# A change to a kernel

A Trainium2 kernel in Tile. Each change is traced through the code before it is run; then its result is given, and at the end why.

## The inputs

From the reference program:

~~~python
D_MODEL = 1024
BATCH = 1
SEQ = 2048
DEPTH = 1
D_CONV = 1024
CONV_WIDTH = 31
RWKV_HEAD = 64
RWKV_HEADS = D_MODEL // RWKV_HEAD
D_RWKV = RWKV_HEADS * RWKV_HEAD
DECAY_LORA = 64
AAA_LORA = 64
TS_WIDTH = 3 * D_RWKV + DECAY_LORA + AAA_LORA
SPLITS = (D_CONV, 2 * D_CONV, 3 * D_CONV, 3 * D_CONV + TS_WIDTH, 3 * D_CONV + TS_WIDTH + D_RWKV, 3 * D_CONV + TS_WIDTH + D_RWKV + D_MODEL)
D_IN = 3 * D_CONV + TS_WIDTH + D_RWKV + 2 * D_MODEL
RWKV_SPLITS = (D_RWKV, 2 * D_RWKV, 3 * D_RWKV, 3 * D_RWKV + DECAY_LORA)
RMS_EPS = 1e-6
LN_EPS = 1e-5
GN_EPS = 64e-5
L2_EPS = 1e-12
kernel_name = 'hybrid_conformer_conv_rwkv7_adaln'
_drawn_inputs = setup_inputs
def setup_inputs(seed: int = 0) -> dict:
    key = jax.random.key(seed)
    ks = jax.random.split(key, 24)
    f32 = jnp.float32
    nrm = lambda k, shape, s: jax.random.normal(k, shape, f32) * s
    L = DEPTH
    return {
        'x': nrm(ks[0], (BATCH, SEQ, D_MODEL), 1.0),
        'c': nrm(ks[1], (BATCH, D_MODEL), 1.0),
        'ada_w': nrm(ks[2], (L, D_MODEL, 3 * D_MODEL), 0.5 * D_MODEL ** -0.5),
        'ada_b': nrm(ks[3], (L, 3 * D_MODEL), 0.01),
        'norm_g': 1.0 + nrm(ks[4], (L, D_MODEL), 0.1),
        'w_in': nrm(ks[5], (L, D_MODEL, D_IN), D_MODEL ** -0.5),
        'conv_k': nrm(ks[6], (L, CONV_WIDTH, D_CONV), CONV_WIDTH ** -0.5),
        'conv_b': nrm(ks[7], (L, D_CONV), 0.01),
        'conv_ln_g': 1.0 + nrm(ks[8], (L, D_CONV), 0.1),
        'conv_ln_b': nrm(ks[9], (L, D_CONV), 0.01),
        'w_conv_out': nrm(ks[10], (L, D_CONV, D_MODEL), D_CONV ** -0.5),
        'rwkv_mu': jax.random.uniform(ks[11], (L, TS_WIDTH), f32, 0.0, 1.0),
        'rwkv_w0': jax.random.uniform(ks[12], (L, D_RWKV), f32, -6.0, -1.0),
        'rwkv_w2': nrm(ks[13], (L, DECAY_LORA, D_RWKV), 0.1 * DECAY_LORA ** -0.5),
        'rwkv_a0': nrm(ks[14], (L, D_RWKV), 0.1),
        'rwkv_a2': nrm(ks[15], (L, AAA_LORA, D_RWKV), 0.5 * AAA_LORA ** -0.5),
        'rwkv_k_k': 0.85 + nrm(ks[16], (L, D_RWKV), 0.05),
        'rwkv_k_a': 1.0 + nrm(ks[17], (L, D_RWKV), 0.05),
        'rwkv_r_k': nrm(ks[18], (L, RWKV_HEADS, RWKV_HEAD), 0.1),
        'rwkv_gn_g': 1.0 + nrm(ks[19], (L, D_RWKV), 0.1),
        'rwkv_gn_b': nrm(ks[20], (L, D_RWKV), 0.01),
        'w_rwkv_out': nrm(ks[21], (L, D_RWKV, D_MODEL), D_RWKV ** -0.5),
        'w_out': nrm(ks[22], (L, D_MODEL, D_MODEL), D_MODEL ** -0.5),
        'final_g': 1.0 + nrm(ks[23], (D_MODEL,), 0.1),
    }
def setup_inputs(seed=0):
    import zlib
    import numpy as np
    out = dict(_drawn_inputs(seed))
    spreads = {}
    factors = {'ada_b': 8.0,
     'conv_b': 8.0,
     'conv_ln_g': 7.354,
     'conv_ln_b': 64.0,
     'rwkv_w2': 8.0,
     'rwkv_a0': 8.0,
     'rwkv_k_k': 5.188,
     'rwkv_k_a': 5.671,
     'rwkv_gn_g': 5.049,
     'rwkv_gn_b': 64.0}
    for name, (base, spread) in spreads.items():
        noise = np.random.default_rng([zlib.crc32(name.encode()), seed]).standard_normal(out[name].shape)
        drawn = base * np.exp(spread * noise) if base else spread * noise
        out[name] = __import__('jax').numpy.asarray(drawn.astype(out[name].dtype))
    for name, factor in factors.items():
        out[name] = (out[name] * factor).astype(out[name].dtype)
    return out
~~~

## The kernel

This version passes the check below. Parts that the changes do not touch are left out, as marked.

~~~python
import math
from contextlib import ExitStack, nullcontext
import concourse.bass as bass
import concourse.tile as tile
from concourse import mybir
from concourse.masks import make_identity
from concourse._compat import with_exitstack
F32 = mybir.dt.float32
F32R = mybir.dt.float32r
I32 = mybir.dt.int32
AF = mybir.ActivationFunctionType
ALU = mybir.AluOpType
AX = mybir.AxisListType
PSUM = bass.MemoryType.PSUM
DRAM = bass.MemoryType.DRAM
P = 128
D = 1024
KT = D // P
TB = 512
NTT = TB // P
CH = 64
NCH = TB // CH
# ... lines 23 to 25 left out
RMS_EPS, LN_EPS, GN_EPS, L2_EPS = 1e-6, 1e-5, 64e-5, 1e-12
BKB, T2B, OCB = 1, 2, 2
KRB, TKB, ASB = 4, 4, 4
# ... lines 29 to 47 left out
LAST = ("c0 10 20 c1 21 11 22 c2 23", "c3 12 24 c4 25 13 26 c5 27", "c6 14 30 c7 31 15 32 33 34 35",
        "16 36 37 40 41 17 42 43 44 45 46 47")
DMA_RATE = 405e3
FIRST = 5
FIRST_LAST = 1
HLAST = 9
# ... lines 54 to 61 stand in the diff
        ("rwkv_mu", 25), ("rwkv_w0", 8), ("rwkv_a0", 8), ("rwkv_k_k", 8), ("rwkv_k_a", 8),
        ("rwkv_gn_g", 8), ("rwkv_gn_b", 8), ("rwkv_r_k", 8)]
VOFF, _o = {}, 0
for _n, _w in VECS:
    VOFF[_n] = (_o, _w)
    _o += _w
NV = _o
@with_exitstack
def hybrid_block(ctx: ExitStack, tc: tile.TileContext, x, vecs, convk, w2a2, final_g, ada, w_in, w_co, w_ro, w_o, crow, out,
                 seq=2048, groups=(0, 1, 2, 3), phase2=True, dbg=None):
    NB = seq // TB
    lag = [LAG]
    now, tasks, kind, chains = [0.0], [], [None], [0]
    vt = {n: 0.0 for n in ("DVE", "ACT", "POOL", "SP", "DMA")}
    ready, used, tags = {}, {}, {}
    def size(ap):
        return math.prod(ap.shape[1:])
    cells_ = {}
    def key(ap):
        n = ap.tensor.name
        return f"{n}.{ap.offset % cells_[n] // TB}" if n in cells_ else n
    port = {"DVE": [], "POOL": []}
    def space(ap):
        return str(getattr(ap.tensor, "space", bass.MemoryType.DRAM)).rsplit(".", 1)[-1]
    def in_psum(ap):
        return space(ap) == bass.MemoryType.PSUM
    def on_chip(ap):
        return space(ap) != bass.MemoryType.DRAM
# ... lines 90 to 98 stand in the diff
            if len(free_) >= n:
                t = max(t, free_[n - 1])
            past.append(k_)
            del past[:-3 * n]
        if name == "PE":
            if op == "transpose":
                part, c = False, 0.11
            else:
                K_, M_, N_ = ins[0].shape[0], size(ins[0]), size(ins[1])
                part = K_ <= 64 or M_ <= 64
                c = max(N_, 64) / 600 * (0.27 if M_ <= 64 and K_ <= 64 else 0.53 if part else 1.04)
                if ins[1].dtype == F32R:
# ... lines 111 to 113 left out
            now[0] = t + c
            end = now[0] + 0.165
        elif name == "SP":
            t = max(t, lanes[0])
            vt["SP"] = t + 0.45 + (0.2 if k_[:2] in ("dT", "La", "dn") else 0.0)
            vt["DMA"] = max(vt["DMA"], t) + SLOW.get(k_[:2], size(out) * out.shape[0] * 4 / DMA_RATE)
            end = vt["DMA"] + (LOAD if on_chip(out) else STORE)
            lanes.append(end)
            del lanes[0]
        else:
            n_ = max([size(out)] + [size(a) for a in ins[:1]])
            cols = sum(size(a) == 1 for a in ins[1:])
            sb = [a for a in wide if on_chip(a) and not in_psum(a)]
            if name == "ACT":
                c = (0.163 if in_psum(ins[0]) else 0.2) + 0.824e-3 * n_ + 0.1 * cols
            elif name == "DVE":
# ... lines 130 to 152 left out
        ready[k_] = max(ready.get(k_, 0.0), end)
# ... lines 154 to 176 left out
    for e_, n_ in (("vector", "DVE"), ("scalar", "ACT"), ("gpsimd", "POOL"), ("sync", "SP"), ("tensor", "PE")):
        setattr(nc, e_, Lane(getattr(tc.nc, e_), n_))
    class Task:
        def __init__(self, gen, rank):
# ... lines 181 to 183 left out
            tasks.sort(key=lambda t: t.rank)
    def poll():
        go = True
        while go:
            go = False
            for t in tasks:
                w = t.when()
                if w is not None and w <= now[0]:
# ... lines 192 to 198 left out
    def until(pred):
        poll()
        while not pred():
            ws = [w for w in (t.when() for t in tasks) if w is not None and w > now[0]]
            assert ws, "no task can go on"
            now[0] = min(ws)
            poll()
    def drain(*ts):
        until(lambda: all(t.done for t in ts))
    def after(us):
        at = now[0] + us
        return lambda: at
    def ok(*aps):
        ks = [key(a) for a in aps]
        return lambda: max(ready[q] for q in ks)
    def idle(name, us):
        return lambda: vt[name] - us
    def when(f):
        return lambda: 0.0 if f() else None
    def bank(tag, n=1):
        def f():
            for t_, past in tags.items():
                if t_.startswith(tag + "_"):
                    free_ = sorted((max(ready.get(q, 0.0), used.get(q, 0.0)) for q in past), reverse=True)
                    m = BANKS[tag] - n
                    return free_[m] if len(free_) > m else 0.0
            return 0.0
        return f
    def both(*ws):
        def f():
            r = [w() for w in ws]
            return None if None in r else max(r)
        return f
    def burst(*ws):
        w = both(*ws)
        def f():
            r = w()
            if r is None:
                return r
            return r + lag[0]
        return f
    def joining(*ws):
        w = both(*ws)
        def f():
            r = w()
            return r if r is None else r + lag[0] + (JOIN if chains[0] and not kind[0] else 0.0)
        return f
    class Ring:
        def __init__(self, n, make):
            self.free, self.make = [0.0] * n, make
        def room(self, n=1, keep=0):
            return lambda: sorted(self.free)[n - 1] if len(self.free) >= n + keep else None
        def take(self, name):
            self.free.remove(min(self.free))
            return self.make(name)
        def give(self, *ts):
            for t in ts:
                self.free.append(max(ready.get(key(t), 0.0), used.get(key(t), 0.0)))
    class Slots(Ring):
        def room(self, n=1, keep=0):
            return Ring.room(self, n)
        def __init__(self, slots):
            self.free, self.slots, self.held = [0.0] * len(slots), list(slots), {}
        def take(self, name):
            self.free.remove(min(self.free))
            slot = self.slots.pop(0)
            t = slot(name)
            self.held[key(t)] = slot
            return t
        def give(self, *ts):
            Ring.give(self, *ts)
            self.slots.extend(self.held.pop(key(t)) for t in ts)
    dbg = dbg or {}
    EN = ENT = {0: nc.gpsimd, 1: nc.vector}
    cst = ctx.enter_context(tc.tile_pool(name="cst", bufs=1))
    whl = ctx.enter_context(tc.tile_pool(name="whl", bufs=2))
    dp = ctx.enter_context(tc.tile_pool(name="dp", bufs=1, space=DRAM))
    xT_dram = [dp.tile([P, KT, TB], F32, name=f"xT{b}", tag=f"xT{b}") for b in range(NB)]
    def scratch(n):
        return [[dp.tile([P, TB], F32, name=f"{n}{b}_{j}", tag=f"{n}{b}_{j}") for j in range(KT)] for b in range(NB)]
# ... lines 279 to 282 left out
    grow_d = dp.tile([D], F32, name="grow_d", tag="grow_d")
    ident = cst.tile([P, P], F32, name="ident")
    make_identity(tc.nc, ident)
    v = cst.tile([P, NV], F32, name="v")
    def vc(name, j=None):
        o, w = VOFF[name]
        return v[:, o:o + w] if j is None else v[:, o + j:o + j + 1]
    g_col = cst.tile([P, KT], F32, name="g_col")
    hgate_col = cst.tile([P, KT], F32, name="hgate_col")
    shift_col = cst.tile([P, KT], F32, name="shift_col")
    ones = cst.tile([P, P], F32, name="ones")
    nc.vector.memset(ones, 1.0 / D)
    def rsteps(y, x_, t, eng=None):
        eng = eng or nc.vector
        eng.tensor_scalar(out=y.bitcast(I32), in0=x_.bitcast(I32), scalar1=-0.5, scalar2=float(0x5F3759DF),
                          op0=ALU.mult, op1=ALU.add)
        for _ in range(3):
            yield
            eng.tensor_tensor(out=t, in0=y, in1=y, op=ALU.mult)
            yield
            eng.scalar_tensor_tensor(out=t, in0=t, scalar=-0.5, in1=x_, op0=ALU.mult, op1=ALU.mult)
            yield
            eng.scalar_tensor_tensor(out=y, in0=t, scalar=1.5, in1=y, op0=ALU.add, op1=ALU.mult)
    def rsqrt(y, x_, pool, eng, t=None):
        if t is None:
# ... lines 308 to 313 stand in the diff
    msplit = [MS]
    kept = {}
    wk = {}
    def slices(t_):
        cells_[t_.tensor.name] = math.prod(t_.shape[1:])
        t_ = flat(t_) if len(t_.shape) == 3 else t_
        return [t_[:, n * TB:n * TB + TB] for n in range(t_.shape[1] // TB)]
    def used_up(*ts):
        return lambda: max(max(ready.get(key(t), 0.0), used.get(key(t), 0.0)) for t in ts)
    wlow = {}
    class Cells(Ring):
        def __init__(self, *aps):
            self.cells = []
            self.add(*aps)
        def add(self, *aps):
            for ap in aps:
                ready.setdefault(key(ap), now[0])
                self.cells.append((max(ready[key(ap)], used.get(key(ap), 0.0)), ap))
        give = add
        def room(self, n=1):
            return lambda: sorted(c_[0] for c_ in self.cells)[n - 1] if len(self.cells) >= n else None
        def take(self):
            n = min(range(len(self.cells)), key=lambda i: self.cells[i][0])
            return self.cells.pop(n)[1]
# ... lines 338 to 340 left out
    def quick():
        pool = not wide[0] and max(now[0], vt["POOL"]) <= max(now[0], vt["DVE"]) + POOLW
        return nc.gpsimd if pool else nc.vector
    def some():
        return lambda: (vt["DVE"] if wide[0] else min(vt["POOL"], vt["DVE"])) - AHEAD
    def combos(mat, u):
# ... lines 347 to 349 left out
        def kept_(i, n):
            return dp.tile([P, TB], F32R if n == "wl" else F32, name=f"{n}_{mat}{i}_{u}", tag=f"{n}_{mat}{i}_{u}")
# ... lines 352 to 388 left out
        if gr is not None:
# ... lines 390 to 406 left out
    def mm3k(ps, w, a, k, only=None):
# ... lines 408 to 410 left out
        for t, (ww, aa) in enumerate(((whi, ahi), (whi, alo), (wlo, ahi))):
            for q in range(ms if only in (None, t) else 0):
                qs = slice(q * NS, q * NS + NS)
                nc.tensor.matmul(ps[:, qs], ww[:, k, :], aa[k][:, qs], start=(k == 0 and t == 0 and q == 0),
                                 stop=(k == KT - 1 and t == 2 and q == ms - 1), skip_group_check=ms > 1)
    khook = [None]
    def mm3(ps, w, a):
        for k in range(KT):
            until(lambda: len(a[1]) > k)
            for t in range(3):
                mm3k(ps, w, a, k, t)
                if t < 2:
                    poll()
            if khook[0]:
                khook[0](k)
# ... lines 426 to 432 stand in the diff
            if len(self.src) == 3:
                yield when(lambda: all(l_.here or len(l_.src) == 3 for l_ in loads))
                yield both(wr.room(1), when(lambda: self.src in wk))
                while len(raws.all) < NRAW:
                    raws.all.extend(slices(wr.take("w_raw").bitcast(F32)))
                    raws.add(*raws.all[-2:])
                    yield wr.room(1)
                yield both(wr.room(1), raws.room())
                raw, t_ = raws.take(), wr.take("w_c")
                slot_ = wr.held.pop(key(t_))
                hi, lo = self.hl = slices(t_)
                wr.held[key(hi)] = slot_
                nc.sync.dma_start(raw, wk[self.src])
                back = wlow.get(self.src)
                if back is not None:
                    nc.sync.dma_start(lo.bitcast(F32), back.bitcast(F32))
                yield ok(raw)
                nc.scalar.copy(hi, raw)
                if back is None:
# ... lines 452 to 455 left out
                self.here = True
                if back is None and self.src in plan:
                    i_ = "_".join(str(k) for k in self.src)
                    wlow[self.src] = dp.tile([P, TB], F32R, name=f"wl_{i_}", tag=f"wl_{i_}")
                    yield ok(lo)
                    nc.sync.dma_start(wlow[self.src].bitcast(F32), lo.bitcast(F32))
                self.stored = True
                return
            name, n = self.src
            back = kept.get(self.src)
            if back is not None:
                yield wr.room(2)
                self.hl = wr.take("w_hi"), wr.take("w_lo")
                for t_, b_ in zip(self.hl, back):
# ... lines 470 to 475 stand in the diff
            yield both(ok(st), wr.room(2))
            hi, lo = self.hl = wr.take("w_hi"), wr.take("w_lo")
            nc.scalar.copy(hi, st)
            yield ok(hi)
            dve = max(now[0], vt["POOL"]) > max(now[0], vt["DVE"]) + W2
            (nc.vector if dve else nc.gpsimd).tensor_tensor(out=lo, in0=st, in1=hi.bitcast(F32), op=ALU.subtract)
            wr.give(st)
            self.here = True
            if name in KEPT:
                i = "_".join(str(k) for k in (n if isinstance(n, tuple) else (n,)))
                back = [dp.tile([P, KT, P], F32R, name=f"k{p_}_{name}{i}", tag=f"k{p_}_{name}{i}") for p_ in "hl"]
                kept[self.src] = back
                nc.sync.dma_start(back[0].bitcast(F32), hi.bitcast(F32))
                yield ok(lo)
                nc.sync.dma_start(back[1].bitcast(F32), lo.bitcast(F32))
            self.stored = True
        def drop(self):
            yield when(lambda: self.stored)
            wr.give(*(self.hl if len(self.src) == 2 else self.hl[:1]))
# ... lines 495 to 501 stand in the diff
        w = loads.pop(0)
        assert w.src == src, (w.src, src)
        ahead()
        until(lambda: w.here)
        drain(*evacs[-2:-1])
        ps = pm.tile([P, TB], F32, name="ps_main", tag="main")
        mm3(ps, w.hl, a)
# ... lines 509 to 518 left out
    def xload0(xs):
        xt = l3.tile([P, 2, D], F32, name="x0", tag="uv", bufs=2)
# ... lines 521 to 524 left out
    late = ExitStack()
    pm = ctx.enter_context(tc.tile_pool(name="pm", bufs=2, space=PSUM))
    l3 = ctx.enter_context(tc.tile_pool(name="l3", bufs=3))
    c1 = late.enter_context(tc.tile_pool(name="c1", bufs=1))
    lt = late.enter_context(tc.tile_pool(name="lt", bufs=2))
    pl = ctx.enter_context(tc.tile_pool(name="pl", bufs=1, space=PSUM))
    px = ctx.enter_context(tc.tile_pool(name="px", bufs=PXB, space=PSUM))
    pc = ctx.enter_context(tc.tile_pool(name="pc", bufs=1, space=PSUM))
# ... lines 533 to 535 left out
    e2 = ctx.enter_context(tc.tile_pool(name="e2", bufs=2, side="right"))
    pa = ctx.enter_context(tc.tile_pool(name="pa", bufs=PAB, space=PSUM))
    ab = vc("ada_b")
    bones = c1.tile([P, P], F32R, name="bones")
    bf = lt.tile([P, P], F32, name="bf", tag="oc", bufs=OCB)
# ... lines 541 to 544 left out
    wlo = c1.tile([P, 2, P], F32R, name="wlo")
    for i in range(2):
        nc.vector.tensor_scalar(out=wlo[:, i, :], in0=ident, scalar1=0.0, scalar2=None, op0=ALU.mult)
    one1 = c1.tile([P, 1], F32, name="one1")
    nc.vector.memset(one1, 1.0)
    keep = c1.tile([P, TB], F32, name="keep")
    nc.vector.memset(keep, 1.0)
    nc.vector.memset(keep[:, 0::CH], 0.0)
    maskA = c1.tile([P, 4, CH], F32, name="maskA")
    m64 = lt.tile([64, 2, CH], F32, name="m64", tag="oc", bufs=OCB)
# ... lines 555 to 558 left out
    for q_, i in ((0, 0), (1, 1), (2, 1), (3, 0)):
        nc.vector.tensor_copy(maskA[0:64, q_, :], m64[:, i, :])
    ck = c1.tile([P, KT, CONVW], F32, name="ck")
    tail = c1.tile([P, KT, HALO], F32, name="tail")
    nc.vector.memset(tail, 0.0)
    carry = c1.tile([P, 25], F32, name="carry")
# ... lines 565 to 571 stand in the diff
        return xp.tile([P, TB], F32, name=name, tag="hx")
    hx = Ring(HXB, hx0)
    hx1 = hx
    t2r = Ring(T2B, lambda name: e2.tile([P, TB], F32, name=name, tag="t2", bufs=T2B))
    wr = Slots([lambda name: whl.tile([P, KT, P], F32R, name=name, tag="w", bufs=WB)] * WB)
    def xnorm(b, tts):
        held = []
        for tt in tts:
            t0 = b * TB + tt * P
            ss = e2.tile([P, 8], F32, name="ss")
            xh = []
            yield hx.room(3, 1)
            for half in range(2):
                xt = hx.take("xt")
                nc.sync.dma_start(xt, x[t0:t0 + P, half * TB:half * TB + TB])
                xh.append(xt)
            xq = hx.take("xsq")
            for half in range(2):
                yield ok(xh[half])
                nc.scalar.activation(xq, xh[half], AF.Square, accum_out=ss[:, half:half + 1])
# ... lines 592 to 601 stand in the diff
            held.append((tt, xh))
        for tt, xh in held:
            for kh in range(2):
                yield burst(ok(xh[kh]), free, bank("late"), hx.room(1, 1))
                pt = pl.tile([P, 4, P], F32, name="late", tag="late")
                for i in range(4):
                    nc.tensor.transpose(pt[:, i, :], xh[kh][:, i * P:(i + 1) * P], ident)
                hx.give(xh[kh])
                xf = hx.take("xTs")
                xo = xf.rearrange("p (a b) -> p a b", a=4)
                for i in range(4):
                    k = kh * 4 + i
                    nc.scalar.activation(xo[:, i, :], pt[:, i, :], AF.Identity, scale=g_col[:, k:k + 1],
                                         bias=shift_col[:, k:k + 1])
                yield ok(xf)
                nc.sync.dma_start(xT_dram[b][:, kh * 4:kh * 4 + 4, tt * P:(tt + 1) * P], xo)
                hx.give(xf)
    def hsplit(h, k, src):
        hi = hp.tile([P, TB], F32R, name="h_hi", tag="h_hi", bufs=HB)
        lo = hp.tile([P, TB], F32R, name="h_lo", tag="h_lo", bufs=HB)
        with tc.high_priority(HP):
            nc.scalar.copy(hi, src)
            nc.vector.tensor_tensor(out=lo, in0=src, in1=hi.bitcast(F32), op=ALU.subtract)
        h[0].append(hi)
        h[1].append(lo)
    def hload(src, hfs, b=0):
        yield when(lambda: normed[0] >= b)
        for k in range(KT):
            if k < HXB:
                yield hx.room(1)
                hf = hx.take("hf")
# ... lines 633 to 635 left out
            nc.sync.dma_start(hf, src(k))
# ... lines 637 to 643 left out
    def hprep0():
# ... lines 645 to 675 left out
        def wsplit():
# ... lines 677 to 679 left out
            else:
                hi = l3.tile([P, KT, P], F32R, name="w_f", tag="tk", bufs=TKB)
                lo = (l3.tile([P, KT, P], F32R, name="w_f", tag="tk", bufs=TKB) if i == 2 else
                      lt.tile([P, KT, P], F32R, name="w_f", tag="La", bufs=1))
# ... lines 684 to 689 left out
                                                      tag=f"k{p_}_in{tiles_[i]}") for p_ in "hl"]
            for b_, t_ in zip(back, wf_[i]):
                nc.sync.dma_start(b_.bitcast(F32), t_.bitcast(F32))
        ss = e2.tile([P, 5, NTT], F32, name="ss0", tag="ss0", bufs=1)
        s2, ss, rs, rt = ss[:, 0:2, :], ss[:, 2, :], ss[:, 3, :], ss[:, 4, :]
        sq_ = [hx0("xsq0") for _ in range(2)]
        for tt in range(NTT // 2):
            for half in range(2):
                hs = slice(half * TB, half * TB + TB)
# ... lines 699 to 712 left out
        def turned(k):
            pt = (pl, pc)[k % 2].tile([P, NTT, P], F32, name="ps_x", tag=("late", "acc")[k % 2])
# ... lines 715 to 792 left out
    def free():
# ... lines 794 to 796 left out
    def pair(G, q_, box):
# ... lines 798 to 838 left out
        KR = l3.tile([P, NCH // 2, 4 * CH], F32, name="KR", tag="KR", bufs=KRB)
# ... lines 840 to 855 left out
        for hh in range(2):
# ... lines 857 to 882 left out
        for c4 in range(NCH // 4):
            yield joining(ok(BK, KR), free, bank("aux", 2))
            pA = [pa.tile([P, 2, 256], F32, name="aux", tag="aux") for _ in range(2)]
            for c in range(4):
                cc, e = (c4 * 4 + c) // 2, c % 2
                es = slice(e * 128, e * 128 + 128)
                for hh in range(2):
                    hs = slice(64 * hh, 64 * hh + 64)
# ... lines 891 to 897 left out
        tk = l3.tile([P, NCH, P], F32, name="tk", tag="tk", bufs=TKB)
        for c4 in range(NCH // 4):
            yield burst(ok(BK), free, bank("aux"))
            pt = pa.tile([P, 4, P], F32, name="aux", tag="aux")
            for c in range(4):
                cc, e = (c4 * 4 + c) // 2, c % 2
# ... lines 904 to 911 left out
        if q_ == 0:
            G.uv = l3.tile([P, NCH, 2, P], F32, name="uv", tag="uv", bufs=2)
        uv = G.uv
# ... lines 915 to 921 left out
        G.R[q_].update(KR=KR, tk=tk, pe=pe)
# ... lines 923 to 927 left out
    def opened(b, g, h, lora):
        G = Group()
        G.b, G.g, G.h, G.lora, G.tri, G.pairs, G.chained, G.gated, G.normed = b, g, h, lora, 0, 0, False, False, False
        G.merged = False
        G.prior, G.uv, G.As = Gs[-2] if len(Gs) > 1 else None, None, []
        G.dN = dp.tile([2, 2, NCH // 2, 2, 2, 32], F32, name="dN", tag="dN", bufs=3)
        G.R = [{}, {}]
# ... lines 935 to 937 left out
    def group(G, before):
        g, b, As, R = G.g, G.b, G.As, G.R
# ... lines 940 to 986 left out
        for q in range(2):
            for e in range(2):
                p0 = 64 - 64 * e
                for bk in range(2):
                    sl = slice(p0 + 32 * bk, p0 + 32 * bk + 32)
                    nc.sync.dma_start(heads(As[q])[sl, e::2, sl], dT[:, q, :, :, e, bk, :].rearrange("i h c t -> i (h c) t"))
                yield idle("SP", 0.1)
        yield when(lambda: G.pairs == 2 and (before is None or before.chained))
        uv = G.uv
        yield ok(*As)
        Tn = lt.tile([P, 2, 2, NCH // 2, CH], F32, name="Tn", tag="La", bufs=1)
        Qs = lt.tile([P, 2, 2, NCH // 2, 32], F32, name="Qs", tag="i2")
        tk = [r_["tk"] for r_ in R]
        left, right = slice(0, 32), slice(32, 64)
        def quarters(e):
            p0 = 64 - 64 * e
            return slice(p0, p0 + 32), slice(p0 + 32, p0 + 64)
        every = [(q, hh, c) for q in range(2) for hh in range(2) for c in range(NCH // 2)]
        nc.gpsimd.memset(Tn[:, :, :, :, right], 0.0)
        for b_, col in ((0, left), (1, right)):
            for e in (1, 0):
                sl = quarters(e)[b_]
                for q in range(2):
                    nc.vector.transpose(heads(Tn[:, q])[sl, :, col], heads(As[q])[sl, e::2, sl])
            if b_ == 0:
                yield both(ok(Tn, uv), free, bank("late"), bank("aux", 2), bank("xo", 2))
                locked[0] = True
                chains[0] += 1
                pq = [p_.tile([P, 2, 2, NCH // 2, 32], F32, name=n_, tag=n_) for p_, n_ in ((pl, "late"), (pa, "aux"))]
                for n in range(32):
                    e, (q, hh, c) = n % 2, every[n // 2]
                    lo_, hi_ = quarters(e)
                    nc.tensor.matmul(pq[e][hi_, q, hh, c, :], As[q][lo_, hh, 2 * c + e, hi_], Tn[lo_, q, hh, c, left],
                                     start=(n < 2), stop=(n >= 30), skip_group_check=True)
                with tc.high_priority(HP):
                    for e in (1, 0):
                        hi_ = quarters(e)[1]
                        nc.vector.tensor_copy(Qs[hi_], pq[e][hi_])
        yield ok(Qs, Tn)
        for n, (q, hh, c) in enumerate(every):
            for e in range(2):
                hi_ = quarters(e)[1]
                nc.tensor.matmul(pq[e][hi_, q, hh, c, :], As[q][hi_, hh, 2 * c + e, hi_], Qs[hi_, q, hh, c, :],
                                 start=(n == 0), stop=(n == 15), skip_group_check=True)
        with tc.high_priority(HP):
            for e in (1, 0):
                hi_ = quarters(e)[1]
                nc.vector.tensor_copy(Tn[hi_, :, :, :, left], pq[e][hi_])
        yield both(ok(Tn, uv), bank("xo", 2))
        def banks():
            return [p_.tile([P, NCH // 2, P], F32, name=n_, tag=n_) for p_, n_ in ((pl, "late"), (pa, "aux"))]
        py = banks()
        xv = [px.tile([P, 2, 2, P], F32, name="xo", tag="xo") for _ in range(2)]
        for n in range(32):
            e, cc, hh, m = n % 2, n // 2 % 4, n // 8 % 2, n // 2 % 8
            q, pr_, vr, hs = (n // 16) ^ e, prow(e), vrow(e), slice(64 * hh, 64 * hh + 64)
            kw = dict(start=(m == 0), stop=(m == 7), skip_group_check=True)
            nc.tensor.matmul(py[q][pr_, cc, hs], Tn[pr_, q, hh, cc, :], tk[q][pr_, 2 * cc + e, hs], **kw)
            cl, qv, hv = m // 4, m // 2 % 2, m % 2
            cv, hs = 4 * q + 2 * cl + e, slice(64 * hv, 64 * hv + 64)
            nc.tensor.matmul(xv[q][pr_, cl, qv, hs], As[qv][vr, hv, cv, kcol(e)], uv[vr, cv, qv, hs], **kw)
        with tc.high_priority(HP):
            for e in range(2):
                for half in range(2):
                    nc.scalar.copy(uv[prow(e), 4 * half + e:4 * half + 4:2], xv[half][prow(e)])
            for e in range(2):
                for q in range(2):
                    nc.vector.tensor_copy(tk[q][prow(e), e::2, :], py[q][prow(e)])
        yield both(ok(*tk), bank("late"))
        pg = banks()
        for n in range(16):
            e, cc, hh = n % 2, n // 2 % 4, n // 8
            for q in range(2):
                pr_ = prow(e ^ q)
                nc.tensor.matmul(pg[e ^ q].rearrange("p c (h n) -> p h c n", h=2)[prow(e), hh, cc, :], Tn[pr_, q, hh, cc, :],
                                 As[q][pr_, hh, 2 * cc + (e ^ q), rcol(e ^ q)], start=(n < 2), stop=(n >= 14),
                                 skip_group_check=True)
        with tc.high_priority(HP):
            for e in range(2):
                for q, cp in enumerate((nc.scalar.copy, nc.vector.tensor_copy)):
                    cp(As[q][prow(e), :, e::2, rcol(e)], pg[e].rearrange("p c (h n) -> p h c n", h=2)[prow(e ^ q)])
        locked[0], G.merged = False, True
        O = uv[:, 0::2]
        Sg = S[g]
        yield ok(*tk)
        xo = [px.tile([P, 4, P], F32, name="xo", tag="xo") for _ in range(2)]
        every = [(q, hh, slice(64 * hh, 64 * hh + 64)) for q in range(2) for hh in range(2)]
        for c in range(NCH):
# ... lines 1075 to 1106 stand in the diff
                    for i in range(2):
                        nc.scalar.copy(O[vrow(i), cc], xo[i][vrow(i), 0:2])
            yield ok(Sg, uv)
        G.chained = True
        chains[0] -= 1
        yield ok(uv)
        O16 = O.rearrange("p a q (h n) -> p a (q h) n", n=64)
        st = lt.tile([P, 16], F32, name="gst", tag="gst")
        rs = lt.tile([P, 16], F32, name="grs", tag="grs")
        def r4(a):
            return a.rearrange("p (a b) -> p a b", a=NTT)
# ... lines 1118 to 1123 left out
        for half in range(2):
            yield ok(uv)
            Dm = lt.tile([P, 8, 64], F32, name="Dm", tag="oc", bufs=OCB)
# ... lines 1127 to 1130 left out
        yield idle("DVE", AHEAD + 0.1)
        rsqrt(rs, st, lt, nc.vector)
        yield ok(rs)
        nc.gpsimd.tensor_tensor(out=O16, in0=O16, in1=bc(rs), op=ALU.mult)
        yield ok(uv)
        yield when(lambda: G.gated)
        for q in range(2):
            pr = 2 * g + q
            yield hx.room(2)
            zb, zr = hx.take("zb"), hx.take("zr")
            nc.sync.dma_start(zb, bv_dram[b][pr])
            nc.sync.dma_start(zr, ro_dram[b][pr])
            yield burst(free, bank("late"))
            po = pl.tile([P, NTT, P], F32, name="late", tag="late")
            for tt in range(NTT):
                nc.tensor.transpose(po[:, tt, :], O[:, tt, q, :], ident)
            oc = lt.tile([P, TB], F32, name="oc", tag="oc", bufs=OCB)
# ... lines 1148 to 1216 left out
    def lnorm_first(b, hx, ys=None):
# ... lines 1218 to 1236 left out
        ps = pl.tile([P, TB], F32, name="late", tag="late")
# ... lines 1238 to 1261 left out
        ps = pl.tile([P, TB], F32, name="late", tag="late")
# ... lines 1263 to 1266 left out
        for n, _ in enumerate(rsteps(rl, qs, rt)):
# ... lines 1268 to 1300 left out
    def lora_parts(lf, out_):
# ... lines 1302 to 1318 left out
        for dst, sl, os_ in todo_:
            nc.scalar.copy(dst[os_], lx[os_])
        hx.give(lf, ll, lx)
        out_.extend((lw, la))
    def gate_col():
        sr = []
        yield hx.room(5, 1)
        pre = [(hx.take("sr"), hx.take("srt")) for _ in range(2)]
        for half in range(2):
            hs = slice(half * TB, half * TB + TB)
            s_, t_ = pre[half]
            nc.sync.dma_start(s_, crow[hs].unsqueeze(0).broadcast_to([P, TB]))
            yield ok(s_)
            nc.scalar.activation(t_, s_, AF.Tanh, scale=0.5)
            yield ok(t_)
            nc.vector.tensor_scalar(out=t_, in0=t_, scalar1=0.5, scalar2=0.5, op0=ALU.mult, op1=ALU.add)
            nc.vector.tensor_tensor(out=s_, in0=s_, in1=t_, op=ALU.mult)
            hx.give(t_)
            sr.append(s_)
        hg = e2.tile([P, 2, KT], F32, name="hg", tag="hg", bufs=1)
        for k in range(KT):
            yield hx.room(2, 1)
            sts = []
            for half in range(2):
                st_ = hx.take("ada")
                nc.sync.dma_start(st_, ada[16 + k][:, half * TB:half * TB + TB])
                sts.append(st_)
            for half in range(2):
                yield both(ok(sts[half]), idle("DVE", AHEAD + 0.1))
                nc.vector.scalar_tensor_tensor(out=sts[half], in0=sts[half], scalar=1.0, in1=sr[half], op0=ALU.mult,
                                               op1=ALU.mult, accum_out=hg[:, half, k:k + 1])
                hx.give(sts[half])
        hx.give(*sr)
# ... lines 1352 to 1359 stand in the diff
            if g == 1:
                normed[0] = b + 1
        if b == 1 and g == 0:
            yield from gate_col()
        if b and g == (0 if b + 1 == NB else 1):
# ... lines 1365 to 1367 left out
        if b:
            for _ in range(LATE_W[b][g]):
# ... lines 1370 to 1372 left out
    more = Slots([slot_of(e2, "u", 3)] * 3 + [slot_of(e2, "yj", 1)])
# ... lines 1374 to 1378 left out
    def lend(n):
        yield hx.room(n)
        for _ in range(n):
            more.free.append(min(hx.free))
            hx.free.remove(min(hx.free))
            more.slots.append(hx0)
    def last_norm():
        yield when(lambda: len(convs) == KT * NB and convs[-1].done)
# ... lines 1387 to 1423 left out
    plan.extend([(m, i, u) for s_ in range(NB // 2) for m in ("ro", "co", "o") for i in
                 ((0, 4, 6, 2, 1, 3, 5) if s_ or m != "ro" else (0, 1, 6, 4, 2, 3, 5)) for u in range(4)])
    def slot(b, g, h, lora, new):
        G = opened(b, g, h, lora)
# ... lines 1428 to 1460 left out
    with tc.manual_schedule():
# ... lines 1462 to 1489 left out
        class Pairs:
            def __init__(self):
                self.free = []
            def room(self):
                return lambda: min(self.free) if self.free else None
            def take(self):
                self.free.remove(min(self.free))
                return [hp.tile([P, TB], F32R, name=n_, tag=n_, bufs=HB) for n_ in ("h_hi", "h_lo")]
            def give(self, hl_):
                self.free.append(max(max(ready[key(t_)], used.get(key(t_), 0.0)) for t_ in hl_))
# ... lines 1500 to 1502 left out
            def room(self, n):
                return when(lambda: True) if n in self.got or self.rooms is None else self.rooms()
# ... lines 1505 to 1533 left out
        class Combos:
# ... lines 1535 to 1566 left out
            def parts(self):
# ... lines 1568 to 1570 left out
                for n in self.order:
                    s_ = (b11, b21, None, b12, b11, b21, b22)[n]
                    for k in range(len(self.quads[n]), 4):
                        yield when(lambda: need[n](k)) if n in need else s_[k][0]
                        src = s_[k][1]() if s_ else self.t2[k]
# ... lines 1576 to 1597 left out
        def wino(mat, quads, order, bank_, sink):
            turn[0] += 1
            for i in order:
                q, ws = quads[i], []
                for n in range(4):
# ... lines 1603 to 1611 left out
                    for k in range(4):
                        until(lambda: len(q) > k)
                        w_ = ws[k if mat == "o" else n]
                        for t, (a_, b_) in enumerate(((0, 0), (0, 1), (1, 0))):
                            kw = dict(start=(start and k == 0 and t == 0), stop=(stop and k == 3 and t == 2),
                                      skip_group_check=True)
# ... lines 1618 to 1752 left out
        def lend_cells():
# ... lines 1754 to 1768 left out
            sp = more_["sp"] = ctx.enter_context(tc.tile_pool(name="sp", bufs=1, reuse_waits="tile"))
# ... lines 1770 to 1827 left out
        for m, s_ in seq_:
# ... lines 1829 to 1833 left out
        def final(b0):
# ... lines 1835 to 1863 left out
            def finish(b_, ns):
                m = len(ns)
                yield when(lambda: all((b_, n, h_) in have for n in ns for h_ in range(2)))
                vs, rs, rt = [sp.tile([P, 4], F32, name=n_, tag=n_, bufs=2)[:, :m] for n_ in ("vs", "rs", "rt")]
                yield both(ok(sq), idle("DVE", AHEAD))
                s_ = sq[:, b_, ns[0]:ns[0] + m, :]
# ... lines 1870 to 1885 left out
        for c_, (m, s_) in zip(todo, seq_):
# ... lines 1887 to 1928 left out
~~~

## The check

Each version is built for the chip and then run in the instruction-level simulator with its race detector on. The run must end, and the outputs must be finite and agree with the reference within bounds. A version can fail by a data race, a semaphore race, a deadlock, NaN or inf, wrong values, a read of memory that it has not written, or a refusal by the build. The simulator fills memory that was never written with NaN and refuses most reads of bytes that still belong to an earlier tile. Tile gives a tile its slot at its first write; tiles of one tag take their slots in the order in which the code first writes them, while other ready work may be reordered; a deadlock over slots is found when the kernel is built.

## Change 1, to the kernel above

~~~diff
--- before.py
+++ after.py
@@ -54,8 +54,9 @@
 AHEAD = 0.7
 BANKS = {"aux": 2, "late": 1, "xo": 2}
 JOIN, LAG = 6.0, 1.0
-SEM = 0.16
-LOAD, STORE, LANES = 2.1, 1.5, 8
+SEM = 0.13
+STORE, LANES = 1.5, 8
+LOAD = 2.4
 XN = ((0, 1), (2, 3), (), ())
 T_VAL, T_GATE, T_COG, T_R, T_K, T_V, T_LORA, T_ROG, T_GC, T_GR = 0, 8, 16, 24, 32, 40, 48, 49, 57, 65
 VECS = [("c", 8), ("ada_b", 24), ("norm_g", 8), ("conv_b", 8), ("conv_ln_g", 8), ("conv_ln_b", 8),
@@ -90,9 +91,16 @@
     lanes = [0.0] * LANES
     SLOW = {"dA": 0.2, "dT": 0.79, "La": 1.03, "dn": 0.19, "As": 0.18}
     FREE = {"DVE": 0.085, "ACT": 0.1, "POOL": 0.045}
+    rows = {}
     def note(name, op, out, ins, extra=0.0, wide=()):
         k_ = key(out)
-        t = max([now[0], vt.get(name, 0.0), used.get(k_, 0.0) if name != "PE" or k_[:2] != "xo" else 0.0] + [ready.get(key(a), 0.0) + SEM for a in ins])
+        if name in FREE:
+            r_ = out.start_partition, out.shape[0]
+            turn_ = 0.0 if rows.get(name, r_) == r_ else FREE[name] + 0.025
+            rows[name] = r_
+        else:
+            turn_ = 0.0
+        t = max([now[0], vt.get(name, 0.0) + turn_, used.get(k_, 0.0) if name != "PE" or k_[:2] != "xo" else 0.0] + [ready.get(key(a), 0.0) + SEM for a in ins])
         if k_ not in ready and getattr(out.tensor, "tag", None) and out.tensor.name not in cells_:
             past, n = tags.setdefault(out.tensor.tag, []), out.tensor.tag_meta.bufs
             free_ = sorted((max(ready.get(q, 0.0), used.get(q, 0.0)) for q in past), reverse=True)
@@ -308,6 +316,13 @@
             t = pool.tile(list(x_.shape), F32, name="rs_t", tag="rs_t")
         for _ in rsteps(y, x_, t, eng):
             pass
+    def root(y, x_, t):
+        nc.vector.tensor_scalar(out=y.bitcast(I32), in0=x_.bitcast(I32), scalar1=-0.5, scalar2=float(0x5F3759DF),
+                                op0=ALU.mult, op1=ALU.add)
+        for _ in range(3):
+            nc.vector.tensor_scalar(out=t, in0=y, scalar1=y, scalar2=x_, op0=ALU.mult, op1=ALU.mult)
+            nc.vector.tensor_scalar(out=t, in0=t, scalar1=-0.5, scalar2=1.5, op0=ALU.mult, op1=ALU.add)
+            nc.vector.tensor_scalar(out=y, in0=y, scalar1=t, scalar2=None, op0=ALU.mult)
     def flat(ap):
         return ap.rearrange("p a b -> p (a b)")
     wsrc = {"in": w_in, "co": w_co, "ro": w_ro, "o": w_o}
@@ -426,7 +441,8 @@
             poll()
     class Load:
         def __init__(self, src, task=True):
-            self.src, self.here, self.stored = src, False, False
+            self.src, self.here, self.stored, self.hl = src, False, False, None
+            self.prior = loads[-2] if len(loads) > 1 else None
             if task:
                 Task(self.steps(), 1)
         def steps(self):
@@ -470,6 +486,8 @@
                     nc.sync.dma_start(t_.bitcast(F32), b_.bitcast(F32))
                 self.here = self.stored = True
                 return
+            if self.prior is not None:
+                yield when(lambda: self.prior.hl is not None)
             yield wr.room(1)
             st = wr.take("w_st").bitcast(F32)
             nc.sync.dma_start(st, wsrc[name][n])
@@ -495,7 +513,7 @@
     plan, loads, evacs = [], [], []
     depth = [NLD]
     def ahead():
-        while plan and len(loads) < (depth[0] if len(plan[0]) == 3 else 3 if plan[0] in kept else 2):
+        while plan and len(loads) < (depth[0] if len(plan[0]) == 3 else 3):
             loads.append(Load(plan.pop(0)))
     def project(a, src):
         ahead()
@@ -565,7 +583,7 @@
     nc.vector.memset(carry, 0.0)
     S = []
     for g in range(4):
-        s_ = c1.tile([P, 2, P], F32, name=f"S{g}")
+        s_ = c1.tile([P, 2, 64], F32, name=f"S{g}")
         nc.vector.memset(s_, 0.0)
         S.append(s_)
     def hx0(name):
@@ -592,10 +610,10 @@
             hx.give(xq)
             vs, rs = ss[:, 2:3], ss[:, 3:4]
             yield ok(xq)
-            nc.vector.tensor_tensor(out=vs, in0=ss[:, 0:1], in1=ss[:, 1:2], op=ALU.add)
-            nc.vector.tensor_scalar(out=vs, in0=vs, scalar1=1.0 / D, scalar2=RMS_EPS, op0=ALU.mult, op1=ALU.add)
+            nc.vector.tensor_scalar(out=vs, in0=ss[:, 0:1], scalar1=ss[:, 1:2], scalar2=RMS_EPS * D, op0=ALU.add, op1=ALU.add)
+            nc.vector.tensor_scalar(out=vs, in0=vs, scalar1=1.0 / D, scalar2=None, op0=ALU.mult)
             yield idle("DVE", AHEAD + 0.1)
-            rsqrt(rs, vs, e2, nc.vector, ss[:, 4:5])
+            root(rs, vs, ss[:, 4:5])
             for kh in range(2):
                 yield idle("DVE", AHEAD + 0.1)
                 nc.vector.tensor_scalar(out=xh[kh], in0=xh[kh], scalar1=rs, scalar2=None, op0=ALU.mult)
@@ -1075,32 +1093,27 @@
             cc, e = c // 2, c % 2
             pr_, b_ = prow(e), xo[e]
             es = slice(e * 128, e * 128 + 128)
-            Se = lt.tile([P, 2, P], F32, name="Se", tag="Se", bufs=1)
-            for q in range(2):
-                nc.tensor.matmul(b_[:, q, :], R[q]["KR"][:, cc, es], Sg[:, q, :], start=(q == 0), stop=False,
+            Se = lt.tile([P, 2, 64], F32, name="Se", tag="Se", bufs=1)
+            for n, (q, hh, hs) in enumerate(every):
+                nc.tensor.matmul(b_[:, q, hs], R[q]["KR"][hs, cc, es], Sg[hs, q, :], start=(n == 0), stop=False,
                                  skip_group_check=True)
             with tc.high_priority(HP):
                 for q in range(2):
                     nc.scalar.mul(Se[:, q, :], Sg[:, q, :], R[q]["pe"][:, c:c + 1])
                 nc.vector.tensor_tensor(out=uv[pr_, c], in0=b_[pr_, 0:2], in1=uv[pr_, c], op=ALU.add)
             yield ok(uv)
-            if e == 0:
-                for q in range(2):
-                    nc.tensor.matmul(b_[:, 2 + q, :], R[q]["tk"][:, c, :], uv[:, c, q, :], start=False, stop=(q == 1),
-                                     skip_group_check=True)
-            else:
-                for q, hh, hs in every:
-                    nc.tensor.matmul(b_[hs, 2 + q, 0:64], R[q]["tk"][:, c, hs], uv[:, c, q, hs], start=False,
-                                     stop=(q + hh == 2), skip_group_check=True)
+            for q, hh, hs in every:
+                nc.tensor.matmul(b_[hs, 2 + q, 0:64], R[q]["tk"][:, c, hs], uv[:, c, q, hs], start=False,
+                                 stop=(q + hh == 2), skip_group_check=True)
             if e:
                 for n, (q, hh, hs) in enumerate(every):
                     for i in range(2):
                         nc.tensor.matmul(xo[i][vrow(i), q, hs], As[q][:, hh, c - 1 + i, rcol(i)], uv[:, c - 1 + i, q, hs],
                                          start=False, stop=(n == 3), skip_group_check=True)
             with tc.high_priority(HP):
-                for q, hh, hs in every:
-                    nc.vector.scalar_tensor_tensor(out=Sg[hs, q, hs], in0=b_[hs, 2 + q, slice(0, 64) if e else hs],
-                                                   scalar=R[q]["pe"][hs, c:c + 1], in1=Se[hs, q, hs],
+                for q in range(2):
+                    nc.vector.scalar_tensor_tensor(out=Sg[:, q, :], in0=b_[:, 2 + q, 0:64],
+                                                   scalar=R[q]["pe"][:, c:c + 1], in1=Se[:, q, :],
                                                    op0=ALU.mult, op1=ALU.add)
             if e:
                 with tc.high_priority(HP):
@@ -1352,8 +1365,14 @@
         nc.vector.tensor_tensor(out=hgate_col, in0=hg[:, 0, :], in1=hg[:, 1, :], op=ALU.add)
         nc.vector.tensor_tensor(out=hgate_col, in0=hgate_col, in1=ab[:, 16:24], op=ALU.add)
         nc.vector.tensor_scalar(out=hgate_col, in0=hgate_col, scalar1=0.5, scalar2=None, op0=ALU.mult)
-        yield ok(hgate_col)
-        nc.sync.dma_start(grow_d.rearrange("(n p) -> p n", p=P), hgate_col)
+        yield burst(ok(hgate_col), free, bank("late"), hx.room(1))
+        pt = pl.tile([P, TB], F32, name="late", tag="late")
+        nc.tensor.transpose(pt[0:KT, 0:P], hgate_col, ident)
+        gt = hx.take("gt")
+        nc.scalar.copy(gt[0:KT, 0:P], pt[0:KT, 0:P])
+        yield ok(gt)
+        nc.sync.dma_start(grow_d.rearrange("(n p) -> n p", p=P), gt[0:KT, 0:P])
+        hx.give(gt)
     def sides(b, g):
         if b + 1 < NB:
             yield from xnorm(b + 1, XN[g])
~~~

### Trace

1. The diff, hunk by hunk.
- Constants: `SEM`, `LOAD` feed the timing model that steers task order.
- `note`: adds `rows` and `turn_`, read from `out.start_partition`.
- `root`: a new reciprocal root built from `tensor_scalar` only.
- `Load`: gains `hl=None` and `prior`; raw-weight loads wait on `prior.hl`; `ahead` allows depth 3.
- `S{g}`: [P,2,128] becomes [P,2,64]; `Se` likewise.
- `xnorm`: the mean-square statistic and the call to `root`.
- Chain: KR matmuls go from two with K=128 to four with K=64, into bank `xo[e]`; the tk update has one form; the state update is two full-partition ops.
- `gate_col`: a PE transpose through `late`, an `hx` slot `gt`, and a row-shaped store to `grow_d`.

2. Timing model. `SEM`, `LOAD` and `turn_` emit no instruction. They move `now` and the task choices. Tile still derives the real dependencies from accesses. `rows.get(name, r_) == r_` is true on the first call, so `turn_` is 0 there. Whether an AP has `start_partition` is not shown by any printed line, so nothing is concluded from it.

3. `root` algebra. The seed is the same `-0.5` multiply plus `0x5F3759DF` as in `rsteps`. Each trip gives t = y·y·x, then t = 1.5 − 0.5t, then y = y·t, the same Newton step. Operands are [P,1]. The Trainium skill's VectorE page requires two [P,1] scalars of one instruction to share a dtype; `y` and `x_` are both F32. `t` is `ss[:, 4:5]`, written before it is read. Same-engine reads after writes get their waits from Tile.

4. Statistic. `vs = (s0 + s1 + 1e-6·1024)/1024` equals the old `(s0+s1)/1024 + 1e-6`. Columns 0 and 1 of `ss` come from the two `accum_out` writes, and the values keep their meaning.

5. Loads. With loads [B, C], a new D is built before it is appended, so `loads[-2]` is B. D takes its staging slot only after B has its hi/lo pair. Can three stagings starve the pair requests? Just before D starts, the current weight holds 2, B holds 2, C holds 1 and D may hold 1. C needs 2, and dropping the current weight supplies them. If D takes those first, D gives its staging back and B's drop serves C. The current weight itself cannot be starved by D, since D waits for B. `prior` is set before `Task(...)` is made, so the lambda always finds it. `WB` is left out, so an exact slot total cannot be formed; the printed order shows no cycle.

6. State shape. The old `Sg` held head hh at [hs, q, hs] with zeros elsewhere; the new one holds it at [hs, q, 0:64]. `memset(s_, 0.0)` covers all 2·64 columns. `Se[:, q, :]` is fully written by two `scalar.mul` before the update. The update reads `b_[:, 2+q, 0:64]` on all 128 partitions: hh=0 writes partitions 0–63 and hh=1 writes 64–127, for both q. In each head's rows the value is tk[:, hs]ᵀ·uv[:, q, hs], the wanted diagonal block. One PSUM input and SBUF operands are legal on VectorE.

7. KR values. For q=0, hh=0 the output `b_[:, 0, 0:64]` is KR[0:64, cc, es]ᵀ · Sg[0:64, 0, :], shape 128×64. The old product over K=128 had zeros in the other head's rows, so this matches. Columns per bank are 4·128 = 512 fp32, one 2 KiB bank.

8. Accumulation bits. n=0 has start=True with M=128, clearing all four quadrants of `xo[e]`. n=1,2,3 write disjoint column ranges with clear bits and overwrite. The tk matmuls meet clear bits in columns 256–319 and 384–447 and overwrite. For odd c, the As matmuls add to columns 0–255, whose bits are set. In issue order the flags are right, for c=0, c=3 and c=7 alike.

9. Row tiles. Does issue order suffice for those four? `KR[hs, ...]` with hh=0 starts at partition 0 with K=64; with hh=1 it starts at 64. The sequence is rows 0–63, 64–127, 0–63, 64–127, all into `b_ = xo[e]`, all with M=128, so every quadrant of one bank. The Trainium skill's PSUM page states that TensorE writes from different row tiles of one tiling mode into one bank × quadrant collide: an error from 4 fp32 columns up. Here N is 64.

10. Is there a wait between n=0 and n=1? Both are on TensorE, both read `Sg` after the same `yield ok(Sg, uv)`, and no other engine's result comes between. `yield ok` is a host-side scheduling point in any case. Tile gives two TensorE instructions queue order only for a shared bank, and that does not cover different row tiles. The TensorE page has tiled matmuls starting about 4 ns apart, so n=0 is still streaming when n=1 writes. Disjoint columns do not help, since the rule is bank × quadrant.

11. Does the old code do this elsewhere in print? `py[q]` and `xv[q]` use `q = (n // 16) ^ e`, so adjacent matmuls of different row tiles go to different banks; at n=15→16 one bank changes row tile, but the output partitions `prow(e)` change too. `pg[e ^ q]` always takes rows `prow(e ^ q)`, one row tile per bank. `pq[e]` moves from `lo_` to `hi_` rows only after the `Qs` copy has waited for the first batch. The old KR, tk and As matmuls of the chain all used K=128. So the new four are the first printed pair of row tiles in one bank and quadrant without a wait. It occurs at c=0 of the first group and every c after.

12. The tk matmuls keep K=128 and split output partitions, which are column tiles; those may share a bank on disjoint partitions. The removed e==0 branch takes no wait with it.

13. `gate_col`. Input [128,8] with `ident` gives [8,128] in `pt[0:8, 0:128]`, and the copy writes `gt[0:8, 0:128]`, exactly what the DMA reads. `"(n p) -> n p"` puts value n·128+p at the same DRAM place as before. `late` is taken, used and copied with no yield between, behind `free` and `bank("late")`. The body of `free` is left out, but the other `late` users in print yield on the same condition. `gt` is given back after its DMA is issued, and Tile orders slot reuse.

14. Weighing. Values, flags, shapes and the new store hold on paper. The slot change has an unseen constant but no visible cycle. The one fault found is certain in the code: alternating 64-row tiles writing the same bank and quadrants of `xo[e]` with nothing but queue order. The forecast is a PSUM bank conflict at the first chain step. The doubt is whether the simulator's detector models two TensorE writes this way; if it does not, the numbers come out right and the version passes.

Verdict before the run: it fails with a data race (chance of passing: 42 in 100).

### Result

The version failed with a data race.

~~~text
PsumBankConflict: PSUM bank conflict (core 0): PE WRITE(xo_2959) and the earlier PE WRITE(xo_2959) both use PSUM bank 3, partitions 0-31, and nothing orders them: the earlier instruction is PE instruction #1177 and engine PE is only synchronized with PE instructions through #1131. PSUM collision: two Tensor Engine matmuls from different row tiles (stationary operands at SBUF partitions 0 and 64, tiling mode 64x128) write the same PSUM bank quadrant (partitions 0-127 and 0-127) without ordering. The PE array runs different row tiles of one tiling mode concurrently; on trn2 this is NRT error 1004 (PSUM_COLLISION) at 4 or more fp32 columns per matmul and silently wrong sums at 1-2 columns.
Prior Instruction I-2962 :  PE Matmult wait:S[Activation_49]>=236 out=[dt.float32@xo_2959_set:[[512, 128], [1, 64]]] in=[dt.float32@S0_400_set:[[128, 64], [1, 64]], dt.float32@KR_1005_set:[[1024, 64], [1, 128]]] start_tensor_calc=True stop_tensor_calc=False tile_size=(64, 128) tile_position=(0, 0) 
Current Instruction I-2963 :  PE Matmult out=[dt.float32@xo_2959_set+64:[[512, 128], [1, 64]]] in=[dt.float32@S0_400_set+8192:[[128, 64], [1, 64]], dt.float32@KR_1005_set+65536:[[1024, 64], [1, 128]]] start_tensor_calc=False stop_tensor_calc=False tile_size=(64, 128) tile_position=(64, 0) 
~~~

## Trying a fix

Steps 9 and 10 found this: I-2962 and I-2963 are the `KR` matmuls n=0 and n=1, at rows 0 and 64, both writing `xo_2959` in bank 3. Keeping each head's row tile in its own bank supplies separation without restoring the padded state.

~~~diff
--- before.py
+++ after.py
@@ -1088,5 +1088,5 @@
         Sg = S[g]
         yield ok(*tk)
-        xo = [px.tile([P, 4, P], F32, name="xo", tag="xo") for _ in range(2)]
+        xo = [px.tile([P, 4, 2, 64], F32, name="xo", tag="xo") for _ in range(2)]
         every = [(q, hh, slice(64 * hh, 64 * hh + 64)) for q in range(2) for hh in range(2)]
         for c in range(NCH):
@@ -1096,22 +1096,23 @@
             Se = lt.tile([P, 2, 64], F32, name="Se", tag="Se", bufs=1)
             for n, (q, hh, hs) in enumerate(every):
-                nc.tensor.matmul(b_[:, q, hs], R[q]["KR"][hs, cc, es], Sg[hs, q, :], start=(n == 0), stop=False,
+                nc.tensor.matmul(xo[hh][:, e, q, :], R[q]["KR"][hs, cc, es], Sg[hs, q, :], start=(e + q == 0), stop=False,
                                  skip_group_check=True)
             with tc.high_priority(HP):
                 for q in range(2):
                     nc.scalar.mul(Se[:, q, :], Sg[:, q, :], R[q]["pe"][:, c:c + 1])
-                nc.vector.tensor_tensor(out=uv[pr_, c], in0=b_[pr_, 0:2], in1=uv[pr_, c], op=ALU.add)
+                for _, hh, hs in every[:2]:
+                    nc.vector.tensor_tensor(out=uv[pr_, c, :, hs], in0=xo[hh][pr_, e], in1=uv[pr_, c, :, hs], op=ALU.add)
             yield ok(uv)
             for q, hh, hs in every:
-                nc.tensor.matmul(b_[hs, 2 + q, 0:64], R[q]["tk"][:, c, hs], uv[:, c, q, hs], start=False,
+                nc.tensor.matmul(b_[hs, 2, q, :], R[q]["tk"][:, c, hs], uv[:, c, q, hs], start=False,
                                  stop=(q + hh == 2), skip_group_check=True)
             if e:
                 for n, (q, hh, hs) in enumerate(every):
                     for i in range(2):
-                        nc.tensor.matmul(xo[i][vrow(i), q, hs], As[q][:, hh, c - 1 + i, rcol(i)], uv[:, c - 1 + i, q, hs],
-                                         start=False, stop=(n == 3), skip_group_check=True)
+                        nc.tensor.matmul(xo[hh][vrow(i), i, q, :], As[q][:, hh, c - 1 + i, rcol(i)], uv[:, c - 1 + i, q, hs],
+                                         start=False, stop=(q + i == 2), skip_group_check=True)
             with tc.high_priority(HP):
                 for q in range(2):
-                    nc.vector.scalar_tensor_tensor(out=Sg[:, q, :], in0=b_[:, 2 + q, 0:64],
+                    nc.vector.scalar_tensor_tensor(out=Sg[:, q, :], in0=b_[:, 2, q, :],
                                                    scalar=R[q]["pe"][:, c:c + 1], in1=Se[:, q, :],
                                                    op0=ALU.mult, op1=ALU.add)
@@ -1119,5 +1120,6 @@
                 with tc.high_priority(HP):
                     for i in range(2):
-                        nc.scalar.copy(O[vrow(i), cc], xo[i][vrow(i), 0:2])
+                        for _, hh, hs in every[:2]:
+                            nc.scalar.copy(O[vrow(i), cc, :, hs], xo[hh][vrow(i), i])
             yield ok(Sg, uv)
         G.chained = True
~~~

`xo[hh]` now receives only head hh's row tile, so adjacent `KR` matmuls differ in bank. Each tile still fills 2048 bytes per partition. The even chunk's first matmul clears each bank's bits; the odd chunk then overwrites its own clear columns, and `As` adds to set ones. The `tk` results use separate columns in `xo[e]`. The main risks are a missed index, tracking of the longer-lived bits, or a fault hidden behind the collision. Chance of passing: 80 in 100.

The patched version passed the check.

The run confirms the patched version as a whole, in the simulator and not on a chip. The patch cures the fault and keeps the [P, 2, 64] state. It gives up the single `uv` add, now two per chunk, and two output copies per chunk pair, now four. "`xo[hh]` now receives only head hh's row tile" holds for the `KR` matmuls alone: `tk` matmuls of both heads also write `xo[e]`.

## Why change 1 failed

The deciding rule is in the Trainium skill's PSUM page: TensorE writes from different row tiles of one tiling mode into one PSUM bank and quadrant need ordering between them. Before the change, `R[q]["KR"][:, cc, es]` with `Sg[:, q, :]` gave K=128, hence a single row tile, and the zero off-diagonal blocks of the [P, 2, P] state kept the heads apart. A chip would be harmed: the page measures PSUM_COLLISION for such writes.

The trace in hindsight. Steps 9 and 10 decided it. Some side statements are false, and none bears on the verdict. Step 10 puts the four KR matmuls behind `yield ok(Sg, uv)`, but at c=0 the wait before them is `yield ok(*tk)`. Step 11 says that one bank changes row tile at n=15→16, but `py[1]` and `xv[1]` both do there, and `py[0]` and `xv[0]` do at n=17; the output partitions `pr_` change in all four. Step 13 says that the other `late` users in print yield on the same condition, but the `banks()` calls for `py` and `pg` follow waits without `free`, and the wait before `py` has no `bank("late")` either. Step 14's doubt, whether the detector models two TensorE writes this way, is settled: it does. The failing version was built and reached the simulator, so `out.start_partition` in `note` exists and the build found no deadlock over slots, which closes the doubts of steps 2 and 5 that far. The patched version keeps `root`, the new statistic, `self.prior` with depth 3 and the transposed `grow_d` store, and it passed, so the check found no second fault in them. Step 5's slot count also leaves out the staging slot that B may still hold when D starts, since `self.hl` is set before `wr.give(st)`. Step 5 rested on the left-out `WB`, and step 13 partly on the left-out body of `free`; both showed that the code was left out.

To carry over. When a matmul with K=128 is split into 64-row halves to skip zero blocks, check whether any two halves that start at different SBUF partitions write the same PSUM bank and quadrant with no wait that orders the later after the earlier. Neither disjoint columns nor TensorE queue order protects them.
